# A change to a kernel

A Trainium2 kernel in raw Bass. Each change is traced through the code before it is run; then its result is given, and at the end why.

## The inputs

From the reference program:

~~~python
D_MODEL = 1024
BATCH = 1
SEQ = 512
DEPTH = 1
DEC_BATCH = 8
DEC_SEQ = 8
PAST_LEN = 1024
PAGE_SIZE = 128
C_CONV = 512
CONV_K = 31
N_HEADS = 8
N_KV = 2
HEAD_DIM = 64
HPG = N_HEADS // N_KV
CMP_BLOCK = 32
CMP_STRIDE = 16
CMP_RATIO = CMP_BLOCK // CMP_STRIDE
SEL_BLOCK = 64
N_SEL = 16
WINDOW = 512
Q_BLOCK = 128
ROPE_THETA = 10000.0
FORCE_BONUS = 1000.0
NEG_INF = -1e30
N_GROUPS = 4
EXP_PER_GROUP = 8
N_EXPERTS = N_GROUPS * EXP_PER_GROUP
TOP_K_IN_GROUP = 2
D_EXPERT = 128
EPS = 1e-6
KV_W = N_KV * HEAD_DIM
IN_SPLITS = (2 * C_CONV, N_HEADS * HEAD_DIM, KV_W, KV_W, KV_W, KV_W, KV_W, KV_W, 3 * N_HEADS, 2 * D_MODEL)
IN_COLS = sum(IN_SPLITS)
kernel_name = 'hybrid_conformer_nsa_hmoe_step'
~~~

The reference program's inputs, by name, type and shape:

~~~text
x_prompt: float32 [1, 512, 1024]
x_sample: float32 [8, 8, 1024]
cache_k_cmp: float32 [1, 80, 128, 2, 64]
cache_v_cmp: float32 [1, 80, 128, 2, 64]
cache_k_sel: float32 [1, 80, 128, 2, 64]
cache_v_sel: float32 [1, 80, 128, 2, 64]
state_k_win: float32 [1, 8, 512, 2, 64]
state_v_win: float32 [1, 8, 512, 2, 64]
state_conv: float32 [1, 8, 30, 512]
page_table: int32 [8, 8]
g_mix: float32 [1, 1024]
w_in: float32 [1, 1024, 4376]
w_dw: float32 [1, 31, 512]
b_dw: float32 [1, 512]
conv_norm_g: float32 [1, 512]
conv_norm_b: float32 [1, 512]
w_conv_out: float32 [1, 512, 1024]
w_ck1: float32 [1, 32, 64, 64]
b_ck1: float32 [1, 64]
w_ck2: float32 [1, 64, 64]
w_cv1: float32 [1, 32, 64, 64]
b_cv1: float32 [1, 64]
w_cv2: float32 [1, 64, 64]
w_nsa_out: float32 [1, 512, 1024]
w_o: float32 [1, 1024, 1024]
g_ffn: float32 [1, 1024]
w_rg: float32 [1, 1024, 4]
b_rg: float32 [1, 4]
w_re: float32 [1, 1024, 32]
b_re: float32 [1, 32]
w_gate: float32 [1, 32, 1024, 128]
w_up: float32 [1, 32, 1024, 128]
w_down: float32 [1, 32, 128, 1024]
g_final: float32 [1024]
~~~

## The kernel

This version passes the check below. Parts that the changes do not touch are left out, as marked.

~~~python
from contextlib import ExitStack
import numpy as np
import concourse.bass as bass
from concourse import mybir
F32 = mybir.dt.float32
BF16 = mybir.dt.bfloat16
I32 = mybir.dt.int32
U16 = mybir.dt.uint16
ALU = mybir.AluOpType
ACT = mybir.ActivationFunctionType
AX = mybir.AxisListType
P = 128
D = 1024
KD = D // P
SEQ, DB, DS = 512, 8, 8
NS_TOK = DB * DS
T = SEQ + NS_TOK
NT = (T + P - 1) // P
TS = [min(P, T - P * i) for i in range(NT)]
QT = SEQ // P
C = 512
# ... lines 22 to 24 left out
HD = 64
NKV = 2
HPG = 4
# ... lines 28 to 41 left out
NE = 32
# ... lines 43 to 65 left out
J_LN = J_S + (DB // 2) * S_PER
# ... lines 67 to 69 left out
J_RT = J_N2 + KD
J_POS = J_RT + 1
J_MOE = J_POS + 1
E_PER = 8
BR = 64
N_OVER = (2 * T - 1) // BR + 1
NBLK = NE + N_OVER
NPAIR = NBLK // 2
NUSUAL = NE // 2 + 3
MAX_OVER = 2 * T // BR
def build(nc, a):
    o = a["outs"]
    with ExitStack() as ctx:
        def sem(name):
            return ctx.enter_context(nc.semaphore(name))
        def sb(name, shape, dt=F32):
            return ctx.enter_context(nc.sbuf_tensor(name, shape, dt))
        ps = ctx.enter_context(nc.psum_tensor("ps", [P, SLOTS, 1024], F32))
        def slot(j):
            return ps[:, j % SLOTS, :]
# ... lines 90 to 93 left out
        def highest(eng, sems, wants):
            for s in range(SLOTS):
                mine = [c for slot_, c in wants if slot_ == s]
# ... lines 97 to 101 left out
        def claim(pe, j, it=None, per=0, after=()):
# ... lines 103 to 112 left out
        def give(ins, j):
            ins.then_inc(emptied[j % SLOTS], 1)
        class Steps:
            def __init__(self, eng, s):
                self.eng, self.s, self.n, self.base = eng, s, 0, None
            def do(self, ins):
                self.n += 1
                ins.then_inc(self.s, 1)
                self.sync()
            def mark(self, ins):
                self.n += 1
                ins.then_inc(self.s, 1)
# ... lines 125 to 147 left out
        ident = sb("ident", [P, P])
# ... lines 149 to 158 left out
        onesC = sb("onesC", [P, P])
        cosT = sb("cosT", [P, T])
        sinT = sb("sinT", [P, T])
        cosR = sb("cosR", [P, NT, 32])
# ... lines 163 to 168 stand in the diff
        cnb = sb("cnb", [P, CC])
        b1 = sb("b1", [HD, 2])
# ... lines 171 to 174 left out
        ss = sb("ss", [P, 3, 8])
        rs = sb("rs", [P, 3, 8])
        mhalf = sb("mhalf", [P, 8])
        dest = sb("dest", [P, NT, 2], I32)
        eid = sb("eid", [P, 2 * N_OVER], I32)
        ARENA = 13900
        arena = sb("arena", [P, ARENA])
        def cut(at, *shape, parts=P, base=None):
            base = arena[:, :] if base is None else base
            n = 1
            for x in shape:
                n *= x
            v = base[0:parts, at:at + n]
            if len(shape) == 2:
                v = v.rearrange("p (a b) -> p a b", b=shape[1])
            if len(shape) == 3:
                v = v.rearrange("p (a b c) -> p a b c", b=shape[1], c=shape[2])
            if len(shape) == 4:
                v = v.rearrange("p (a b c d) -> p a b c d", b=shape[1], c=shape[2], d=shape[3])
            return v
        k1, k2 = keep1[:, :], keep2[:, :]
        mg_flat = mgT[:, :, :].rearrange("p a b -> p (a b)")
# ... lines 197 to 203 left out
        xs = cut(0, NT, D)
# ... lines 205 to 254 left out
        xs2 = cut(0, NT, D, base=k1)
        wr = cut(0, KD, NR, base=mg_flat)
        lg = cut(288, NT, NR, base=mg_flat)
        brow = cut(632, NR, base=mg_flat)
# ... lines 259 to 265 stand in the diff
        tri = cut(7910, P, base=mg_flat)
        cv_flat = cv[:, :, :].rearrange("p a b -> p (a b)")
        ye = [cut(1024 * s, D, base=cv_flat) for s in range(2)]
        sil = [cut(2048 + P * s, P, base=cv_flat) for s in range(2)]
# ... lines 270 to 278 stand in the diff
        s_wkv = sem("s_wkv")
        s_wring = [sem(f"s_wring{s}") for s in range(4)]
        s_sq = sem("s_sq")
# ... lines 282 to 289 left out
        s_pads = sem("s_pads")
# ... lines 291 to 321 left out
        s_var = sem("s_var")
        s_merged = sem("s_merged")
# ... lines 324 to 331 stand in the diff
        s_dest = sem("s_dest")
        s_eid = sem("s_eid")
# ... lines 334 to 348 left out
        strides_of = {n: a[n].rearrange("l n (s r) g d -> (l n s) (r g d)", r=16) for n in ("cache_k_cmp", "cache_v_cmp")}
        quads_of = {n: a[n].rearrange("l n (s r) g d -> (l n s) (r g d)", r=4) for n in ("cache_k_sel", "cache_v_sel")}
# ... lines 351 to 356 stand in the diff
            (b1[:, 0:1], a["b_ck1"].rearrange("l e -> e l")),
            (b1[:, 1:2], a["b_cv1"].rearrange("l e -> e l")),
# ... lines 359 to 371 left out
        idx_loads += [(pidx[n * 32:(n + 1) * 32, DB // 2:], quad_pt[n:n + 1, :].to_broadcast([32, 2 * DB])) for n in range(4)]
        ALL_CONST = 16 * len(consts)
        firsts = [(ident[:, :], a["c_ident"]), (mhalf[:, :], a["c_mhalf"]), (gmix[:, :], a["g_mix"].rearrange("l (k p) -> p (l k)", p=P))]
# ... lines 375 to 385 stand in the diff
                    n = 2 * c + 1 - half
                    if n >= 4:
                        take(sp, J_GLU + n - 4)
                    col = U0 + half * C + c * P
# ... lines 390 to 393 left out
            with sp.Fori(0, 4) as it:
                for u in range(4):
                    take(sp, J_MG - 4 + u, it=it, per=4)
                    sp.dma_start(wring[u], w_in_v[:, :, bass.ds(it * (4 * P) + (MG0 + u * P), P)]).then_inc(s_wring[u], 16)
# ... lines 398 to 409 left out
            with sp.Fori(0, 2) as it:
                for u in range(2):
                    take(sp, J_Q + (u - 2) * Q_PER, it=it, per=2 * Q_PER)
                    for g in range(NKV):
                        sp.dma_start(wq[u][:, :, g * HD:(g + 1) * HD], wqv[:, :, g, bass.ds(it * 2 + u, 1), :].rearrange("p k c e -> p k (c e)")).then_inc(s_wq[u], 16)
            skw, svw = (a[n][0].rearrange("b (k r) g d -> r b k (g d)", r=P) for n in ("state_k_win", "state_v_win"))
            def others(it):
                take(sp, J_S - 10, it=it, per=S_PER)
                for b in range(2):
                    sp.dma_start(kwraw[:, b, :, :], skw[:, bass.ds(it * 2 + b, 1), :, :].rearrange("r b k c -> r (b k) c")).then_inc(s_kw, 16)
                take(sp, J_S - 1, it=it, per=S_PER)
                for b in range(2):
# ... lines 422 to 424 left out
                    sp.dma_start(vwin[:, b, :, :], svw[:, bass.ds(it * 2 + b, 1), :, :].rearrange("r b k c -> r (b k) c")).then_inc(s_vw, 16)
            sp.dma_start(a["xscratch"], a["c_zero"].to_broadcast([NBLK * BR, D])).then_inc(s_zero, 16)
            sp.dma_start(a["yscratch"][NUSUAL * P:, :], a["c_zero"].to_broadcast([(NPAIR - NUSUAL) * P, D])).then_inc(s_zero, 16)
# ... lines 428 to 439 left out
            sp.dma_start(gfin, a["g_final"].rearrange("(o n) -> o n", o=1).to_broadcast([P, D])).then_inc(s_gfin, 16)
            sp.wait_ge(s_merged, KD)
            with nc.allow_non_contiguous_dma(reason="a few columns"):
                sp.dma_start(wr[:, :, 0:NG], a["w_rg"][0].rearrange("(k p) n -> p k n", p=P)).then_inc(s_wr, 16)
            sp.dma_start(wr[:, :, NG:NR], a["w_re"][0].rearrange("(k p) n -> p k n", p=P)).then_inc(s_wr, 16)
            sp.dma_start(brow[:, 0:NG], a["b_rg"].to_broadcast([P, NG])).then_inc(s_wr, 16)
# ... lines 446 to 481 stand in the diff
                used = sp.value_load(eid[0:1, at(0)], min_val=0, max_val=NE)
                experts = [bass.ds(sp.value_load(eid[0:1, at(N_OVER + u)], min_val=0, max_val=NE - 1), 1) for u in range(2)]
                take(sp, j + 1, it=it, per=2 * E_PER)
                if rows is not None:
# ... lines 486 to 504 stand in the diff
                          (slice((q + 1) * P, (q + 2) * P), (q + 1) % 4) if q + 1 < NUSUAL else None)
            more = more_blocks(sp)
            with sp.If(more < NE):
# ... lines 508 to 514 stand in the diff
                    sp.dma_start(o["y_prompt"][0, i * P:(i + 1) * P, :], h[:, i, :]).then_inc(s_out, 16)
                else:
# ... lines 517 to 530 left out
        def on(t, i):
            return slice(0, TS[i])
        def scales(pool, st, n):
            pool.wait_ge(s_sq, NT * (n + 1))
# ... lines 535 to 550 left out
        def _(pool):
            st = Steps(pool, s_pool)
            nc.gpsimd.memset(ss[:, :, :], 1.0).then_inc(s_pads, 1)
            nc.gpsimd.memset(aP[:, :, 0:PAD], 0.0).then_inc(s_pads, 1)
# ... lines 555 to 558 left out
            for i in range(NT):
# ... lines 560 to 564 left out
                for g in range(NKV):
# ... lines 566 to 573 left out
                    ins = nc.gpsimd.tensor_tensor(y[:, :, g, 1, :], t0, t1, ALU.add)
# ... lines 575 to 610 left out
            for b in range(DB):
                src = a["gscratch"][b * DS:(b + 1) * DS, :].rearrange("t (h r) -> h t r", r=3)
# ... lines 613 to 620 left out
            for name, own, j0 in (("cache_k_cmp", o["k_cmp_p"], J_CMP), ("cache_v_cmp", o["v_cmp_p"], J_CMPV)):
                for r in range(DB // 2):
# ... lines 623 to 626 left out
                    pool.indirect_dma_start(raw[r % 2].rearrange("p a b -> p (a b)"), None, strides_of[name],
                                            bass.IndirectOffsetOnAxis(ap=gidx[:, r:r + 1], axis=0)).then_inc(s_raw[r % 2], 16)
                take(pool, j0 + 5)
                pool.dma_start(raw[0][0:STR_P, :, :], own[0, 0].rearrange("(s r) g d -> s r (g d)", r=16)).then_inc(s_raw[0], 16)
            def gather(name, dst, b, s):
                for half in range(2):
                    n = DB // 2 + 2 * b + half
                    pool.indirect_dma_start(dst[:, half * 4:(half + 1) * 4, :].rearrange("p a b -> p (a b)"), None, quads_of[name],
                                            bass.IndirectOffsetOnAxis(ap=gidx[:, n:n + 1], axis=0)).then_inc(s, 16)
# ... lines 636 to 641 left out
            for pair in range(DB // 2):
                J = J_S + S_PER * pair
                take(pool, J + 4 - S_PER)
                for s in range(2):
                    for g in range(NKV):
                        src = qs[:, s, :, pair * 2 * DS:(pair + 1) * 2 * DS].rearrange("p c (b t) -> p b c t", b=2)
                        dst = qbd[:, s, :, g * HPG * DS:(g + 1) * HPG * DS].rearrange("p b (c t) -> p b c t", t=DS)
# ... lines 649 to 651 left out
                nc.gpsimd.tensor_copy(kdyn[:, :, 2 * DS:2 * DS + HD], kcT[:, pair * 2 * HD:(pair + 1) * 2 * HD].rearrange("p (b n) -> p b n", b=2)).then_inc(s_qbd, 1)
                take(pool, J - 1, J - 2)
                nc.gpsimd.tensor_copy(vst[:, :, 2, :], vcS[:, pair * 2:(pair + 1) * 2, :]).then_inc(s_vst, 1)
# ... lines 655 to 662 left out
            pool.wait_ge(s_dest, 1)
            pool.wait_ge(s_xs, 2 * NT)
            for i in range(NT):
# ... lines 666 to 671 stand in the diff
                    pool.wait_ge(s_ye[s], 16 * ((NPAIR + 1 - s) // 2))
            for s in range(2):
                pool.wait_ge(s_ye[s], 16 * ((NUSUAL + 1 - s) // 2))
            for i in range(NT):
                for k in range(2):
                    pool.indirect_dma_start(got[k][on(h, i), i, :], None, a["yscratch"],
                                            bass.IndirectOffsetOnAxis(ap=dest[on(h, i), i, k:k + 1], axis=0)).then_inc(s_got[i], 16)
            scales(pool, st, 2)
        @block.scalar
        def _(act):
# ... lines 682 to 690 stand in the diff
                nc.scalar.activation(xs[on(xs, i), i, :], h[on(h, i), i, :], ACT.Square, accum_out=ss[on(ss, i), 0, i:i + 1]).then_inc(s_sq, 1)
# ... lines 692 to 697 stand in the diff
            for i in range(NT):
                result_of(act, J_KV + i)
                nc.scalar.activation(gates[on(kv, i), i, :], kv[on(kv, i), i, 6 * P:KVN], ACT.Sigmoid).then_inc(s_gates, 1)
# ... lines 701 to 760 left out
            with act.Fori(0, DB // 2) as it:
# ... lines 762 to 775 left out
                nc.scalar.activation(Ps[:, CMP0 - 2 * DS:CMP0 - DS], snew[:, 0:DS], ACT.Exp, bias=sv[:, 6:7], accum_out=sv[:, 10:11]).then_inc(s_exps, 1)
# ... lines 777 to 786 left out
            for c in range(CC):
# ... lines 788 to 791 left out
                nc.scalar.activation(sq[:, c, :], cv[:, c, :], ACT.Square).then_inc(s_sqd, 1)
# ... lines 793 to 797 left out
            for i in range(NT):
                result_of(act, J_WO + i)
                nc.scalar.activation(xs2[on(h, i), i, :], h[on(h, i), i, :], ACT.Square, accum_out=ss[on(h, i), 1, i:i + 1]).then_inc(s_sq, 1)
# ... lines 801 to 804 left out
            nc.scalar.activation(rt[:, 5, 0:NT * NG], rt[:, 5, 0:NT * NG], ACT.Exp).then_inc(s_ex, 1)
            act.wait_ge(s_sub, 2)
            nc.scalar.activation(rt[:, 12, 0:NT], rt[:, 12, 0:NT], ACT.Exp).then_inc(s_ex, 1)
            def activate(j, s, it=None):
                take(act, j + 1, it=it, per=E_PER)
                result_of(act, j + 1 - 8, it=it, per=E_PER)
                nc.scalar.activation(sil[s], slot(j + 1)[:, 0:P], ACT.Silu).then_inc(s_sil, 1)
            def results(j, s, stored, rows, it=None):
                act.wait_ge(s_ye[s], stored) if stored is not None else None
                for half in range(2):
                    take(act, j + 2 + half, it=it, per=E_PER)
# ... lines 816 to 843 stand in the diff
        @block.vector
        def _(dve):
# ... lines 846 to 848 left out
            for i in range(NT):
                r = on(h, i)
                V.tensor_scalar(xs[r, i, :], h[r, i, :], rs[r, 0, i:i + 1], None, ALU.mult).then_inc(s_xs, 1)
# ... lines 852 to 854 left out
            dve.wait_ge(s_pads, 2)
# ... lines 856 to 865 left out
            for c in range(CC):
                at = (c // 2) * 512 + (c % 2) * 240
# ... lines 868 to 876 left out
            for c in range(CC):
                for dst, src in ((cv[:, c, 0:SEQ], aP[:, c, 0:SEQ]),
                                 (cv[:, c, SEQ:T].rearrange("p (b t) -> p b t", t=DS), aS[:, c, :, 0:DS])):
                    V.tensor_scalar(dst, src, wdw[:, c, 0:1], bdw[:, c:c + 1], ALU.mult, ALU.add).then_inc(s_conv, 1)
# ... lines 881 to 886 left out
            for s, j0 in enumerate((J_CMP, J_CMPV)):
# ... lines 888 to 894 left out
                for g in range(NKV):
                    lo = slot(j0 + DB + 1)[0:HD, g * 512:(g + 1) * 512].rearrange("p (b n) -> p b n", b=DB)
# ... lines 897 to 911 left out
            with dve.Fori(0, HPG) as it:
# ... lines 913 to 920 left out
                for kind, qt, g in order:
# ... lines 922 to 931 left out
                    if kind == "O":
# ... lines 933 to 937 left out
                        for g2 in range(NKV):
                            at = otok[:, qt, g2 * HD:(g2 + 1) * HD]
# ... lines 940 to 942 left out
                            ins = V.scalar_tensor_tensor(at, slot(j)[:, 512 + g2 * HD:512 + (g2 + 1) * HD], cc(2), at, ALU.mult, ALU.add)
# ... lines 944 to 948 left out
            with dve.Fori(0, DB // 2) as it:
# ... lines 950 to 973 left out
                for hf in range(2):
                    sl = slot(J + 4)[:, hf * 512:(hf + 1) * 512].rearrange("p (r b n) -> p r b n", r=4, n=16)
                    dropped = imp[:, 4, hf * 8:(hf + 1) * 8].unsqueeze(1).unsqueeze(3).to_broadcast([P, 4, 8, 16])
                    ins = V.tensor_tensor(sl, sl, dropped, ALU.add)
# ... lines 978 to 998 left out
            for c in range(CC):
                ins = V.tensor_tensor(cv[:, c, :], cv[:, c, :], slot(J_LN)[:, 0:T], ALU.subtract)
# ... lines 1001 to 1042 left out
            v3 = lambda n, w: rt[:, n, 0:NT * w].rearrange("p (t w) -> p t w", w=w)
# ... lines 1044 to 1053 left out
            V.tensor_tensor(v3(5, NG), lgG, wide(gm, NG), ALU.subtract).then_inc(s_sub, 1)
# ... lines 1055 to 1060 left out
            V.tensor_tensor(rt[:, 12, 0:NT], rt[:, 4, 0:NT], rt[:, 3, 0:NT], ALU.subtract).then_inc(s_sub, 1)
# ... lines 1062 to 1069 left out
            first, second, either = v3(20, NE), v3(21, NE), v3(22, NE)
            for oh, out in ((oh1, first), (oh2, second)):
                st.do(V.tensor_tensor(by_e(out), gsel.unsqueeze(3).to_broadcast([P, NT, NG, EPG]),
                                      oh.unsqueeze(2).to_broadcast([P, NT, NG, EPG]), ALU.mult))
            V.tensor_tensor(either, first, second, ALU.add).then_inc(s_sub, 1)
# ... lines 1075 to 1086 stand in the diff
            n_over = rt[:, 23, 0:NE]
            st.do(V.tensor_reduce(n_over, over, AX.X, ALU.add))
            st.do(V.tensor_copy(run[0][:, 16:16 + NE], n_over))
            src = 0
            for step in (1, 2, 4, 8, 16):
# ... lines 1092 to 1154 stand in the diff
                st.do(V.scalar_tensor_tensor(h[r, i, :], got[0][r, i, :], rt[r, 15, i:i + 1], h[r, i, :], ALU.mult, ALU.add))
                V.scalar_tensor_tensor(h[r, i, :], got[1][r, i, :], rt[r, 16, i:i + 1], h[r, i, :], ALU.mult, ALU.add).then_inc(s_hy, 1)
# ... lines 1157 to 1162 left out
        def _(pe):
            mm = nc.tensor.matmul
            tr = nc.tensor.transpose
# ... lines 1166 to 1172 left out
            def project(j, weights, x, n_k, it=None, per=0):
                claim(pe, j, it, per)
                for lo, hi in ((0, 512), (512, T)):
                    for k in range(n_k):
                        last = mm(slot(j)[:, lo:hi], weights(k), x[:, k, lo:hi], start=k == 0, stop=k == n_k - 1)
                fill(last, j)
# ... lines 1179 to 1185 stand in the diff
            for i in range(NT):
                j = J_KV + i
# ... lines 1188 to 1203 left out
            for c in range(CC):
                for half in range(2):
                    at = (c // 2) * 512 + (c % 2) * 240 + half * 120
# ... lines 1207 to 1214 left out
                result_of(pe, J_GLU + 2 * c + 1)
            for c in range(CC):
# ... lines 1217 to 1222 stand in the diff
                    project(J_MG + u, lambda k: wring[u][:, k, :], xT, KD, it, 4)
            for s, j0 in enumerate((J_CMP, J_CMPV)):
# ... lines 1225 to 1430 left out
            for i in range(NT):
                for k in range(KD):
                    last = mm(slot(J_RT)[on(h, i), i * NR:(i + 1) * NR], xT[:, k, i * P:i * P + TS[i]], wr[:, k, :], start=k == 0, stop=k == KD - 1)
# ... lines 1434 to 1494 stand in the diff
           "w_re b_re w_gate w_up w_down g_final").split()
KVP, KVS = (1, 1, SEQ, NKV, HD), (1, DB, DS, NKV, HD)
OUTS = [("y_prompt", (1, SEQ, D)), ("y_sample", (DB, DS, D)),
# ... lines 1498 to 1544 left out
def kernel(**inputs):
# ... lines 1546 to 1554 left out
    args["gscratch"] = nc.dram_tensor("gscratch", (NS_TOK, 3 * NH), F32).ap()
# ... lines 1556 to 1559 left out
~~~

## The check

Each version is built for the chip and then run in the instruction-level simulator with its race detector on. The run must end, and the outputs must be finite and agree with the reference within bounds. A version can fail by a data race, a semaphore race, a deadlock, NaN or inf, wrong values, a read of memory that it has not written, or a refusal by the build. The simulator fills memory that was never written with NaN and refuses most reads of bytes that still belong to an earlier tile.

## Change 1, to the kernel above

~~~diff
--- before.py
+++ after.py
@@ -163,6 +163,7 @@
         sinR = sb("sinR", [P, NT, 32])
         gmix = sb("gmix", [P, KD])
         gffn = sb("gffn", [P, KD])
+        gffn2 = sb("gffn2", [P, KD])
         wdw = sb("wdw", [P, CC, TAPS])
         bdw = sb("bdw", [P, CC])
         cng = sb("cng", [P, CC])
@@ -259,7 +260,7 @@
         N_CIDX = NG + EPG + NE + N_OVER + MAX_OVER
         cidx = cut(670, N_CIDX, base=mg_flat)
         rt = cut(780, 26, NT * NE, base=mg_flat)
-        place = cut(4940, (NT + 1) * NE, base=mg_flat)
+        place = cut(8050, 2 * NT * NE, base=mg_flat)
         grid = cut(5140, NE * max(N_OVER, MAX_OVER), base=mg_flat)
         run = [cut(5760 + 48 * s, 16 + NE, base=mg_flat) for s in range(2)]
         xeT = [cut(5860 + 1024 * s, KD, P, base=mg_flat) for s in range(2)]
@@ -270,9 +271,9 @@
         xe = [cut(1024 * s, D, base=k2) for s in range(3)] + [cut(0, D, base=oT_flat)]
         hid = [cut(1024 + P * s, P, base=oT_flat) for s in range(2)]
         got = [cut(0, NT, D, base=k1), cut(0, NT, D)]
-        wgate = [cut(3072 * s, KD, P) for s in range(4)]
-        wup = [cut(3072 * s + 1024, KD, P) for s in range(4)]
-        wdn = [cut(3072 * s + 2048, D) for s in range(4)]
+        wgate = [cut(6144 * s, 2, KD, P) for s in range(2)]
+        wup = [cut(6144 * s + 2048, 2, KD, P) for s in range(2)]
+        wdn = [cut(6144 * s + 4096, 2, D) for s in range(2)]
         s_first = sem("s_first")
         s_const = sem("s_const")
         s_x = sem("s_x")
@@ -324,8 +325,8 @@
         s_wr = sem("s_wr")
         s_sub = sem("s_sub")
         s_ex = sem("s_ex")
-        s_we = [sem(f"s_we{s}") for s in range(4)]
-        s_wd = [sem(f"s_wd{s}") for s in range(4)]
+        s_we = [sem(f"s_we{s}") for s in range(2)]
+        s_wd = [sem(f"s_wd{s}") for s in range(2)]
         s_sil = sem("s_sil")
         s_hid = sem("s_hid")
         s_zero = sem("s_zero")
@@ -351,6 +352,7 @@
         rows = lambda t: t[0].rearrange("b r g d -> (b r) (g d)")
         consts = [
             (gffn[:, :], a["g_ffn"].rearrange("l (k p) -> p (l k)", p=P)),
+            (gffn2[:, :], a["g_ffn"].rearrange("l (p k) -> (l p) k", p=P)),
             (bdw[:, :], a["b_dw"].rearrange("l (c p) -> p (l c)", p=P)),
             (cng[:, :], a["conv_norm_g"].rearrange("l (c p) -> p (l c)", p=P)),
             (cnb[:, :], a["conv_norm_b"].rearrange("l (c p) -> p (l c)", p=P)),
@@ -375,11 +377,15 @@
         def more_blocks(eng):
             n = 2 * NUSUAL - NE
             return eng.value_load(eid[0:1, n:n + 1], min_val=0, max_val=NE)
+        def loads(p, per):
+            late = max(0, p - NE // 2 + 2) // 2
+            return 16 * per * (p // 2 + 1 + late)
         @block.sync
         def _(sp):
             for i in range(QT):
                 sp.dma_start(h[:, i, :], a["x_prompt"][0, i * P:(i + 1) * P, :]).then_inc(s_x, 16)
             sp.dma_start(h[0:NS_TOK, QT, :], a["x_sample"].rearrange("b t d -> (b t) d")).then_inc(s_x, 16)
+            sp.wait_ge(s_x, 16 * NT)
             sp.dma_start(wkv, w_in_v[:, :, KV0:KV0 + KVN]).then_inc(s_wkv, 16)
             for c in range(CC):
                 for half in (1, 0):
@@ -446,36 +452,38 @@
             sp.dma_start(brow[:, NG:NR], a["b_re"].to_broadcast([P, NE])).then_inc(s_wr, 16)
             sp.dma_start(tri, a["c_tri"]).then_inc(s_wr, 16)
             sp.dma_start(cidx, a["c_idx"].to_broadcast([P, N_CIDX])).then_inc(s_wr, 16)
-            def block_weights(u, e):
-                sp.dma_start(wgate[u], a["w_gate"][0, e].rearrange("e (k p) f -> p (e k) f", p=P)).then_inc(s_we[u], 16)
-                sp.dma_start(wup[u], a["w_up"][0, e].rearrange("e (k p) f -> p (e k) f", p=P)).then_inc(s_we[u], 16)
-            def block_downs(u, e):
-                sp.dma_start(wdn[u], a["w_down"][0, e].rearrange("e f n -> f (e n)")).then_inc(s_wd[u], 16)
+            def pair_gates_ups(s, experts):
+                for w, name in ((wgate, "w_gate"), (wup, "w_up")):
+                    for at, e in experts:
+                        sp.dma_start(w[s][:, at, :, :].rearrange("p e k f -> p e (k f)"), a[name][0, e].rearrange("e (p k) f -> p e (k f)", p=P)).then_inc(s_we[s], 16)
+            def pair_downs(s, experts):
+                for at, e in experts:
+                    sp.dma_start(wdn[s][:, at, :], a["w_down"][0, e].rearrange("e f n -> f e n")).then_inc(s_wd[s], 16)
+            BOTH = slice(0, 2)
+            one_by_one = lambda experts: [(slice(u, u + 1), e) for u, e in enumerate(experts)]
             def load_rows(at, s):
                 sp.dma_start(xe[s], a["xscratch"][at, :]).then_inc(s_xe[s], 16)
             def pair_weights(s, experts, j=None, rows=None, it=None):
                 if j is not None:
                     take(sp, j + 1, it=it, per=2 * E_PER)
                     load_rows(*rows)
-                for u in range(2):
-                    block_weights(2 * s + u, experts[u])
+                pair_gates_ups(s, experts)
                 if j is not None:
                     take(sp, j + 3, it=it, per=2 * E_PER)
-                for u in range(2):
-                    block_downs(2 * s + u, experts[u])
+                pair_downs(s, experts)
             take(sp, J_WO + NT - 1)
             for p in range(2):
-                pair_weights(p, [slice(2 * p + u, 2 * p + u + 1) for u in range(2)])
+                pair_weights(p, [(BOTH, slice(2 * p, 2 * p + 2))])
             sp.wait_ge(s_scat, 16 * 2 * NT)
             for p in range(3):
                 load_rows(slice(p * P, (p + 1) * P), p)
             trips = NE // 8 - 1
             with sp.Fori(0, trips) as it:
                 for p in range(4):
-                    pair_weights(p % 2, [bass.ds(it * 8 + (2 * p + u + 4), 1) for u in range(2)], J_MOE + 4 * p,
+                    pair_weights(p % 2, [(BOTH, bass.ds(it * 8 + (2 * p + 4), 2))], J_MOE + 4 * p,
                                  (bass.ds(it * (4 * P) + (p + 3) * P, P), (p + 3) % 4), it)
             for p in range(4 * trips + 2, NE // 2):
-                pair_weights(p % 2, [slice(2 * p + u, 2 * p + u + 1) for u in range(2)], J_MOE + 4 * (p - 2),
+                pair_weights(p % 2, [(BOTH, slice(2 * p, 2 * p + 2))], J_MOE + 4 * (p - 2),
                              (slice((p + 1) * P, (p + 2) * P), (p + 1) % 4))
             sp.wait_ge(s_eid, 2)
             def over_pair(s, at, j, rows, it=None):
@@ -486,19 +494,15 @@
                     load_rows(*rows)
                 sp.nop(nofuse=True)
                 with sp.If(used < NE):
-                    for u in range(2):
-                        block_weights(2 * s + u, experts[u])
+                    pair_gates_ups(s, one_by_one(experts))
                 with sp.Else():
-                    for u in range(2):
-                        sp.sem_inc(s_we[2 * s + u], 32)
+                    sp.sem_inc(s_we[s], 64)
                 take(sp, j + 3, it=it, per=2 * E_PER)
                 sp.nop(nofuse=True)
                 with sp.If(used < NE):
-                    for u in range(2):
-                        block_downs(2 * s + u, experts[u])
+                    pair_downs(s, one_by_one(experts))
                 with sp.Else():
-                    for u in range(2):
-                        sp.sem_inc(s_wd[2 * s + u], 16)
+                    sp.sem_inc(s_wd[s], 32)
             for q in range(NE // 2, NUSUAL):
                 p = q - NE // 2
                 over_pair(p % 2, lambda x: slice(2 * p + x, 2 * p + x + 1), J_MOE + 4 * (q - 2),
@@ -508,7 +512,7 @@
                 for q in range(NUSUAL, NPAIR):
                     experts = [bass.ds(sp.value_load(eid[0:1, n:n + 1], min_val=0, max_val=NE - 1), 1)
                                for n in range(N_OVER + 2 * q - NE, N_OVER + 2 * q - NE + 2)]
-                    pair_weights(q % 2, experts, J_MOE + 4 * (q - 2), (slice(q * P, (q + 1) * P), q % 4))
+                    pair_weights(q % 2, one_by_one(experts), J_MOE + 4 * (q - 2), (slice(q * P, (q + 1) * P), q % 4))
             for i in range(NT):
                 sp.wait_ge(s_final, i + 1)
                 if i < QT:
@@ -666,6 +670,7 @@
                 for k in range(2):
                     pool.indirect_dma_start(a["xscratch"], bass.IndirectOffsetOnAxis(ap=dest[on(h, i), i, k:k + 1], axis=0),
                                             xs2[on(h, i), i, :], None).then_inc(s_scat, 16)
+            pool.wait_ge(s_eid, 2)
             more = more_blocks(pool)
             with pool.If(more < NE):
                 for s in range(2):
@@ -682,9 +687,6 @@
             for dst, src in firsts:
                 with nc.allow_non_contiguous_dma(reason="small vectors, once"):
                     act.dma_start(dst, src).then_inc(s_first, 16)
-            for dst, src in consts:
-                with nc.allow_non_contiguous_dma(reason="small vectors, once"):
-                    act.dma_start(dst, src).then_inc(s_const, 16)
             act.wait_ge(s_x, 16 * NT)
             act.wait_ge(s_pads, 1)
             for i in range(NT):
@@ -692,6 +694,9 @@
             for k in range(1, KD, 2):
                 take(act, J_NORM + k)
                 give(nc.scalar.activation(xT[:, k, :], slot(J_NORM + k)[:, 0:T], ACT.Copy, scale=gmix[:, k:k + 1]), J_NORM + k)
+            for dst, src in consts:
+                with nc.allow_non_contiguous_dma(reason="small vectors, once"):
+                    act.dma_start(dst, src).then_inc(s_const, 16)
             for i in range(NT):
                 take(act, J_KV + i)
                 give(nc.scalar.activation(kv[on(kv, i), i, :], slot(J_KV + i)[on(kv, i), 0:KVN], ACT.Copy), J_KV + i)
@@ -816,28 +821,24 @@
                     give(nc.scalar.activation(ye[s][:, half * 512:(half + 1) * 512], slot(j + 2 + half)[:, 0:512], ACT.Copy), j + 2 + half)
                 result_of(act, j + 2, j + 3, it=it, per=E_PER)
                 act.dma_start(a["yscratch"][rows, :], ye[s]).then_inc(s_ye[s], 16)
-            activate(J_MOE, 0)
+            def pair(p):
+                activate(J_MOE + 4 * p, p % 2)
+                results(J_MOE + 4 * p, p % 2, 16 * (p // 2) if p > 1 else None, slice(p * P, (p + 1) * P))
             for p in range(2):
-                activate(J_MOE + 4 * (p + 1), (p + 1) % 2)
-                results(J_MOE + 4 * p, p, None, slice(p * P, (p + 1) * P))
-            loops = (NUSUAL - 3) // 2
+                pair(p)
+            loops = (NUSUAL - 2) // 2
             with act.Fori(0, loops) as it:
                 for u in range(2):
-                    activate(J_MOE + 4 * (u + 3), (u + 1) % 2, it)
+                    activate(J_MOE + 4 * (u + 2), u, it)
                     results(J_MOE + 4 * (u + 2), u, it * 16 + 16, bass.ds(it * (2 * P) + (u + 2) * P, P), it)
             for p in range(2 + 2 * loops, NUSUAL):
-                if p + 1 < NUSUAL:
-                    activate(J_MOE + 4 * (p + 1), (p + 1) % 2)
-                results(J_MOE + 4 * p, p % 2, 16 * (p // 2), slice(p * P, (p + 1) * P))
+                pair(p)
             act.wait_ge(s_eid, 2)
             act.wait_ge(s_zero, 32)
             more = more_blocks(act)
             with act.If(more < NE):
-                activate(J_MOE + 4 * NUSUAL, NUSUAL % 2)
                 for p in range(NUSUAL, NPAIR):
-                    if p + 1 < NPAIR:
-                        activate(J_MOE + 4 * (p + 1), (p + 1) % 2)
-                    results(J_MOE + 4 * p, p % 2, 16 * (p // 2), slice(p * P, (p + 1) * P))
+                    pair(p)
             for i in range(NT):
                 act.wait_ge(s_hy, i + 1)
                 nc.scalar.activation(got[0][on(h, i), i, :], h[on(h, i), i, :], ACT.Square, accum_out=ss[on(h, i), 2, i:i + 1]).then_inc(s_sq, 1)
@@ -1075,12 +1076,17 @@
             st.do(V.memset(run[0], 0.0))
             st.do(V.memset(run[1], 0.0))
             take(dve, J_POS)
-            give(V.tensor_scalar(place, slot(J_POS)[:, 0:(NT + 1) * NE], float(C), None, ALU.mult), J_POS)
+            give(V.tensor_scalar(place, slot(J_POS)[:, 0:2 * NT * NE], float(C), None, ALU.mult), J_POS)
             result_of(dve, J_POS)
             c0 = NG + EPG
             e_row, blocks, limits = cidx[:, c0:c0 + NE], cidx[:, c0 + NE:c0 + NE + N_OVER], cidx[:, c0 + NE + N_OVER:N_CIDX]
-            before = place[:, 0:NT * NE].rearrange("p (t e) -> p t e", e=NE)
-            total = place[:, NT * NE:(NT + 1) * NE]
+            before = place[:, 0:NT * NE]
+            tile_ends = place[:, NT * NE:2 * NT * NE]
+            for i in range(1, NT):
+                n = slice(i * NE, (i + 1) * NE)
+                st.do(V.tensor_tensor(tile_ends[:, n], tile_ends[:, n], tile_ends[:, (i - 1) * NE:i * NE], ALU.add))
+            total = tile_ends[:, (NT - 1) * NE:]
+            st.do(V.tensor_tensor(before[:, NE:], before[:, NE:], tile_ends[:, 0:(NT - 1) * NE], ALU.add))
             cells = lambda n, w: grid[:, 0:n * w].rearrange("p (n w) -> p n w", w=w)
             over = cells(NE, MAX_OVER)
             st.do(V.tensor_tensor(over, total.unsqueeze(2).to_broadcast([P, NE, MAX_OVER]), limits.unsqueeze(1).to_broadcast([P, NE, MAX_OVER]), ALU.is_gt))
@@ -1092,63 +1098,61 @@
                 st.do(V.tensor_tensor(run[1 - src][:, 16:16 + NE], run[src][:, 16:16 + NE], run[src][:, 16 - step:16 - step + NE], ALU.add))
                 src = 1 - src
             ends = run[src][:, 16:16 + NE]
+            shift = rt[:, 25, 0:NE]
+            st.do(V.tensor_tensor(shift, ends, n_over, ALU.subtract))
+            st.do(V.tensor_scalar(shift, shift, float(BR), float(BR * (NE - 1)), ALU.mult, ALU.add))
+            st.do(V.tensor_tensor(shift, shift, e_row, ALU.subtract))
+            both = rt[:, 20:22, 0:NT * NE].rearrange("p c x -> p (c x)")
+            prod = rt[:, 0:2, 0:NT * NE].rearrange("p c x -> p (c x)")
+            prod_t = prod.rearrange("p (t e) -> p t e", e=NE)
+            at, row, jump = rt[:, 6, 0:2 * NT], rt[:, 7, 0:2 * NT], rt[:, 8, 0:2 * NT]
+            st.do(V.tensor_tensor(prod.rearrange("p (c x) -> p c x", c=2), both.rearrange("p (c x) -> p c x", c=2),
+                                  before.unsqueeze(1).to_broadcast([P, 2, NT * NE]), ALU.mult))
+            st.do(V.tensor_reduce(at, prod_t, AX.X, ALU.add))
+            for out, by_expert in ((row, e_row), (jump, shift)):
+                st.do(V.tensor_tensor(prod_t, both.rearrange("p (t e) -> p t e", e=NE), by_expert.unsqueeze(1).to_broadcast([P, 2 * NT, NE]), ALU.mult))
+                st.do(V.tensor_reduce(out, prod_t, AX.X, ALU.add))
+            st.do(V.tensor_tensor(row, row, at, ALU.add))
+            st.do(V.scalar_tensor_tensor(jump, at, float(BR), jump, ALU.is_ge, ALU.mult))
+            V.tensor_tensor(dest[:, :, :].rearrange("p a b -> p b a"), row.rearrange("p (b a) -> p b a", b=2),
+                            jump.rearrange("p (b a) -> p b a", b=2), ALU.add).then_inc(s_dest, 1)
             owner = cells(N_OVER, NE)
             st.do(V.tensor_tensor(owner, ends.unsqueeze(1).to_broadcast([P, N_OVER, NE]), blocks.unsqueeze(2).to_broadcast([P, N_OVER, NE]), ALU.is_le))
             owners = rt[:, 24, 0:N_OVER]
             st.do(V.tensor_reduce(owners, owner, AX.X, ALU.add))
             V.tensor_copy(eid[:, 0:N_OVER], owners).then_inc(s_eid, 1)
             V.tensor_scalar(eid[:, N_OVER:], owners, float(NE - 1), None, ALU.min).then_inc(s_eid, 1)
-            shift = rt[:, 25, 0:NE]
-            st.do(V.tensor_tensor(shift, ends, n_over, ALU.subtract))
-            st.do(V.tensor_scalar(shift, shift, float(BR), float(BR * (NE - 1)), ALU.mult, ALU.add))
-            st.do(V.tensor_tensor(shift, shift, e_row, ALU.subtract))
-            for k, mine in enumerate((first, second)):
-                at, row, jump = rt[:, 6, 0:NT], rt[:, 0, 0:NT], rt[:, 1, 0:NT]
-                prod = v3(5, NE)
-                st.do(V.tensor_tensor(prod, mine, before, ALU.mult))
-                st.do(V.tensor_reduce(at, prod, AX.X, ALU.add))
-                st.do(V.tensor_tensor(prod, mine, e_row.unsqueeze(1).to_broadcast([P, NT, NE]), ALU.mult))
-                st.do(V.tensor_reduce(row, prod, AX.X, ALU.add))
-                st.do(V.tensor_tensor(prod, mine, shift.unsqueeze(1).to_broadcast([P, NT, NE]), ALU.mult))
-                st.do(V.tensor_reduce(jump, prod, AX.X, ALU.add))
-                st.do(V.tensor_tensor(row, row, at, ALU.add))
-                st.do(V.scalar_tensor_tensor(jump, at, float(BR), jump, ALU.is_ge, ALU.mult))
-                ins = V.tensor_tensor(dest[:, :, k], row, jump, ALU.add)
-                if k == 0:
-                    st.do(ins)
-                else:
-                    ins.then_inc(s_dest, 1)
             def put_rows(j, s, it=None, used=True):
                 take(dve, *([j, j - 7] if used else [j]), it=it, per=E_PER)
-                g = gffn[:, :].unsqueeze(2).to_broadcast([P, KD, P])
+                g = gffn2[:, :].unsqueeze(2).to_broadcast([P, KD, P])
                 give(V.tensor_tensor(xeT[s], slot(j).rearrange("p (k c) -> p k c", c=P), g, ALU.mult), j)
             def gate_up(j, s, n_sil, it=None, used=True):
                 take(dve, *([j + 1, j - 5] if used else [j + 1]), it=it, per=E_PER)
                 dve.wait_ge(s_sil, n_sil)
                 give(V.tensor_tensor(hid[s], slot(j + 1)[:, 512:512 + P], sil[s], ALU.mult), j + 1)
-            put_rows(J_MOE, 0, used=False)
-            put_rows(J_MOE + 4, 1, used=False)
-            gate_up(J_MOE, 0, 1, used=False)
             for p in range(2):
+                put_rows(J_MOE + 4 * p, p, used=False)
+            for p in range(2):
+                gate_up(J_MOE + 4 * p, p, p + 1, used=False)
                 put_rows(J_MOE + 4 * (p + 2), p)
-                gate_up(J_MOE + 4 * (p + 1), 1 - p, p + 2, used=p > 0)
             loops = (NUSUAL - 4) // 2
             with dve.Fori(0, loops) as it:
                 for u in range(2):
+                    gate_up(J_MOE + 4 * (u + 2), u, it * 2 + (u + 3), it)
                     put_rows(J_MOE + 4 * (u + 4), u, it)
-                    gate_up(J_MOE + 4 * (u + 3), 1 - u, it * 2 + (u + 4), it)
-            for p in range(2 + 2 * loops, NUSUAL - 1):
+            for p in range(2 + 2 * loops, NUSUAL):
+                gate_up(J_MOE + 4 * p, p % 2, p + 1)
                 if p + 2 < NUSUAL:
                     put_rows(J_MOE + 4 * (p + 2), p % 2)
-                gate_up(J_MOE + 4 * (p + 1), 1 - p % 2, p + 2)
             dve.wait_ge(s_eid, 2)
             more = more_blocks(dve)
             with dve.If(more < NE):
-                for p in range(NUSUAL - 2, NPAIR - 1):
+                for p in (NUSUAL, NUSUAL + 1):
+                    put_rows(J_MOE + 4 * p, p % 2)
+                for p in range(NUSUAL, NPAIR):
+                    gate_up(J_MOE + 4 * p, p % 2, p + 1)
                     if p + 2 < NPAIR:
                         put_rows(J_MOE + 4 * (p + 2), p % 2)
-                    if p + 1 >= NUSUAL:
-                        gate_up(J_MOE + 4 * (p + 1), 1 - p % 2, p + 2)
             for i in range(NT):
                 r = on(h, i)
                 dve.wait_ge(s_got[i], 32)
@@ -1179,7 +1183,6 @@
             pe.wait_ge(s_first, 16 * len(firsts))
             pe.wait_ge(s_xs, NT)
             norm_transposes(J_NORM, xs)
-            pe.wait_ge(s_const, ALL_CONST)
             for k in range(KD - 4, KD):
                 result_of(pe, J_NORM + k)
             pe.wait_ge(s_wkv, 16)
@@ -1217,6 +1220,7 @@
                 tr(slot(J_CSO)[0:PAD, c * P:(c + 1) * P], aP[:, c, SEQ:SEQ + PAD], ident[:, :])
                 last = tr(slot(J_CSO)[0:NS_TOK, C + c * P:C + (c + 1) * P], anew[:, c, :], ident[:, :])
             fill(last, J_CSO)
+            pe.wait_ge(s_const, ALL_CONST)
             with pe.Fori(0, 4) as it:
                 for u in range(4):
                     pe.wait_ge(s_wring[u], it * 16 + 48)
@@ -1434,61 +1438,54 @@
             fill(last, J_RT)
             pe.wait_ge(s_sub, 3)
             claim(pe, J_POS)
-            chosen = lambda i: rt[on(h, i), 22, i * NE:(i + 1) * NE]
-            for i in range(NT + 1):
-                out = slot(J_POS)[:, i * NE:(i + 1) * NE]
-                for b in range(min(i + 1, NT)):
-                    weights = tri if b == i else onesC[:, :]
-                    last = mm(out, weights[on(h, b), :], chosen(b), start=b == 0, stop=b == min(i, NT - 1))
+            for weights, at in ((tri, 0), (onesC[:, :], NT * NE)):
+                for r, lo, hi in ((slice(0, P), 0, QT * NE), (on(h, QT), QT * NE, NT * NE)):
+                    last = mm(slot(J_POS)[:, at + lo:at + hi], weights[r, :], rt[r, 22, lo:hi], start=True, stop=True)
             fill(last, J_POS)
             def turn(j, s, n_x, it=None):
                 pe.wait_ge(s_xe[s], n_x)
                 claim(pe, j, it, 2 * E_PER)
                 for k in range(KD):
-                    last = tr(slot(j)[:, k * P:(k + 1) * P], xe[s][:, k * P:(k + 1) * P], ident[:, :])
+                    last = tr(slot(j)[:, k * P:(k + 1) * P], xe[s].rearrange("c (p k) -> c p k", k=KD)[:, :, k], ident[:, :])
                 fill(last, j)
             def gates_ups(j, s, n_w, it=None):
                 claim(pe, j + 1, it, 2 * E_PER, after=(j,))
+                pe.wait_ge(s_we[s], n_w)
                 for u in range(2):
-                    pe.wait_ge(s_we[2 * s + u], n_w)
                     for w, at in ((wgate, 0), (wup, 512)):
                         for k in range(KD):
-                            last = mm(slot(j + 1)[:, at + u * BR:at + (u + 1) * BR], w[2 * s + u][:, k, :], xeT[s][:, k, u * BR:(u + 1) * BR],
+                            last = mm(slot(j + 1)[:, at + u * BR:at + (u + 1) * BR], w[s][:, u, k, :], xeT[s][:, k, u * BR:(u + 1) * BR],
                                       start=k == 0, stop=k == KD - 1)
                 fill(last, j + 1)
             def downs(j, s, n_w, it=None):
                 for half in range(2):
                     claim(pe, j + 2 + half, it, 2 * E_PER, after=(j + 1,) if half == 0 else ())
+                    if half == 0:
+                        pe.wait_ge(s_wd[s], n_w)
                     for u in range(2):
-                        if half == 0:
-                            pe.wait_ge(s_wd[2 * s + u], n_w)
                         last = mm(slot(j + 2 + half)[u * BR:(u + 1) * BR, 0:512], hid[s][:, u * BR:(u + 1) * BR],
-                                  wdn[2 * s + u][:, half * 512:(half + 1) * 512], start=True, stop=True)
+                                  wdn[s][:, u, half * 512:(half + 1) * 512], start=True, stop=True)
                     fill(last, j + 2 + half)
-            turn(J_MOE, 0, 16)
-            turn(J_MOE + 4, 1, 16)
-            gates_ups(J_MOE, 0, 32)
             def step(p, j, it, n_x, n_w, n_d):
+                gates_ups(j, p % 2, n_w, it)
                 if n_x is not None:
                     turn(j + 8, (p + 2) % 4, n_x, it)
-                if n_w is not None:
-                    gates_ups(j + 4, (p + 1) % 2, n_w, it)
                 downs(j, p % 2, n_d, it)
-            loops = (NUSUAL - 2) // 4
+            def steps(p0, p1):
+                for p in range(p0, p1):
+                    step(p, J_MOE + 4 * p, None, 16 * ((p + 2) // 4 + 1) if p + 2 < p1 else None, loads(p, 2), loads(p, 1))
+            for p in range(2):
+                turn(J_MOE + 4 * p, p, 16)
+            loops = NE // 8
             with pe.Fori(0, loops) as it:
                 for u in range(4):
-                    step(u, J_MOE + 4 * u, it, it * 16 + 16 * ((u + 2) // 4 + 1), it * 64 + 32 * ((u + 1) // 2 + 1), it * 32 + 16 * (u // 2 + 1))
-            def steps(p0, p1):
-                for p in range(p0, p1):
-                    step(p, J_MOE + 4 * p, None, 16 * ((p + 2) // 4 + 1) if p + 2 < p1 else None,
-                         32 * ((p + 1) // 2 + 1) if p + 1 < p1 else None, 16 * (p // 2 + 1))
+                    step(u, J_MOE + 4 * u, it, it * 16 + 16 * ((u + 2) // 4 + 1), it * 64 + 32 * (u // 2 + 1), it * 32 + 16 * (u // 2 + 1))
             steps(4 * loops, NUSUAL)
             pe.wait_ge(s_eid, 2)
             more = more_blocks(pe)
             with pe.If(more < NE):
                 for p in (NUSUAL, NUSUAL + 1):
                     turn(J_MOE + 4 * p, p % 4, 16 * (p // 4 + 1))
-                gates_ups(J_MOE + 4 * NUSUAL, NUSUAL % 2, 32 * (NUSUAL // 2 + 1))
                 steps(NUSUAL, NPAIR)
 WEIGHTS = ("x_prompt x_sample cache_k_cmp cache_v_cmp cache_k_sel cache_v_sel state_k_win state_v_win state_conv page_table g_mix "
            "w_in w_dw b_dw conv_norm_g conv_norm_b w_conv_out w_ck1 b_ck1 w_ck2 w_cv1 b_cv1 w_cv2 w_nsa_out w_o g_ffn w_rg b_rg "
~~~

### Trace

1. Hunks in order.
   - `gffn2` [P, 8] is added.
   - `place` moves to 8050 in `mg_flat` with 2\*NT\*NE columns.
   - `wgate`, `wup`, `wdn` become two pair buffers. `s_we`, `s_wd` shrink from 4 to 2.
   - A const load for `gffn2` is added, with the helper `loads` and `sp.wait_ge(s_x, 16 * NT)`.
   - Expert loads become pair loads in (p k) row order. The over-pair increments become 64 and 32.
   - Pool gains `wait_ge(s_eid, 2)`.
   - The ACT const DMAs move behind the norm evacuations, and PE's `s_const` wait moves behind `J_CSO`.
   - ACT, DVE and PE reorder the MoE pipeline.
   - The routing arithmetic is batched over both choices, and J_POS becomes four matmuls.

2. Sizes. T=576, NT=5, NE=32, N_OVER=MAX_OVER=18, NPAIR=25, NUSUAL=19. `rt` covers 780..4940. `grid` covers 5140..5716. `run` covers 5760..5856. `xeT` covers 5860..7908. `tri` covers 7910..8038. `place` covers 8050..8370, so no printed cut overlaps it. Is `mg_flat` that long? The declaration is left out. There are 16 J_MG jobs of T columns, which would give 9216, and `tri` already lies far into that range. The old contents are dead there, since `tri` and `wr` are loaded over both ends after `s_merged`. The arena needs 2\*6144=12288 of 13900, the same range as before. `gffn2` adds 32 bytes per partition.

3. J_POS. The first matmul uses `tri[0:128]` with chosen columns 0..128 and writes columns 0..128. The second uses `tri[0:64]` with columns 128..160. The ones pair writes 160..288 and 288..320. All 320 fp32 columns are in one 2 KiB bank. Does a later `start=True` damage an earlier group? The Trainium skill's PSUM page says `first_mm` clears bits and not data. Each group is one matmul on its own columns, so nothing remains to accumulate. Every output covers 128 partitions, so DVE reads written data.

4. Prefixes. For i=1..4, `tile_ends[i] += tile_ends[i-1]`, each under `st.do`, which increments and syncs. `total` is tile 4's slice. `before[:, 32:160] += tile_ends[0:128]` adds the counts of all earlier tiles to the within-tile count. This equals the old triangular sum plus the ones sums, with the same scale C.

5. Batched routing. `rt` has row width 160, so rows 20:22 flatten to 320 contiguous values and rows 0:2 hold `prod`. Reducing [P, 10, 32] gives ten values in order (choice, tile). `dest` viewed as p b a receives `row` viewed with b=2, so choice b and tile a match. Do rows 0, 1, 6, 7, 8 still hold something live? The final combine reads rows 15 and 16, and this block reads 20, 21, 23, 24 and 25; none is overwritten. What left-out lines keep in 7 or 8 cannot be seen, but the printed later reads name neither. `shift` is computed before use. `owner` reuses `grid` only after `n_over` was reduced from `over`.

6. Pool. `s_dest` now fires before `eid` is written. The only pool read of `eid` is `more_blocks(pool)`, and the added `pool.wait_ge(s_eid, 2)` stands before it. The other engines already wait for 2.

7. Layout. Gate and up weights now put row p\*8+k at partition p, block k. `turn` transposes `xe[s]` viewed "c (p k) -> c p k" at k, so partition p of block k holds column p\*8+k. `gffn2` is "(l p) k", the same index. The contraction sums the same 1024 products. `xscratch` rows hold `xs2` before gain, so one gain is applied as before. `w_down` keeps f on partitions. Every SBUF-side view keeps partitions in dim 0.

8. Load counts. A `BOTH` pair gives `s_we` 32 and `s_wd` 16; a late pair gives 64 and 32 in the DMA arm and in the `Else` arm alike. `loads(14,2)` = 32\*8 = 256, eight early pairs. `loads(15,2)`: late = 1//2 = 0, so 256. `loads(16,2)` = 32\*(9+1) = 320 = 256+64. `loads(17,2)` = 320. `loads(18,2)` = 32\*12 = 384. `loads(24,2)` = 32\*18 = 576 = 256+5\*64. The down counts are half. In the PE loop of 4 trips, it=3, u=3 gives 192+64 = 256 and 96+32 = 128, both right. Its last turn is pair 17 with n_x 48+32 = 80, five loads of `xe[1]`, also right. The last trip of sp's loop reads experts up to 27, then pairs 14 and 15 read 28..31.

9. Could a next pair's increments satisfy an older wait? sp reissues `s_we[s]` only after `take(sp, j + 1)` of pair p-2, whose matmuls followed PE's wait. `s_wd[s]` follows `take(sp, j + 3)` in the same way. That take also protects the weight bytes.

10. Pipeline order. PE: turn 0, turn 1, gates 0, turn 2, downs 0, gates 1, turn 3, downs 1. DVE: put 0, put 1, gate_up 0, put 2, gate_up 1, put 3. ACT: activate p, results p. Turn 2 needs put 1; downs 0 needs gate_up 0; gates 1 needs put 1 and gate_up 0. Every dependency precedes its consumer, so no cycle appears. `put_rows(p+2)` takes j-7, which is gates p, before overwriting `xeT`. `gate_up(p)` takes j-5, which is the last downs of p-2, before overwriting `hid`. `activate(p)` awaits gate_up p-2 before overwriting `sil`.

11. Trip ends. The DVE loop runs 7 trips: pairs 2..15, with sil counts 3..16, and puts up to 17. The tail does 16, 17, 18 and puts 18. ACT runs 8 trips: pairs 2..17, then 18, with `it * 16 + 16` = 16\*(p//2). In the extra branch DVE puts 19 and 20. sp loads row 20 after gates 18, which PE has already issued, so PE's turn 20 is not blocked. ACT reads bank 0 of slot j+1 and DVE bank 1; `emptied` comes from DVE after `s_sil`, so both reads precede the next claim.

12. Constants. Between KV and J_CSO, does a consumer depend on the PE `s_const` wait? The `gmix` and `ident` reads belong to `firsts`, under `s_first`. The rotary tables, `wdw` and `bdw` are read by Pool and DVE at points whose preceding waits are left out. Printed matmuls and transposes before the moved wait use `ident`, `xs`, `aP`, `anew`, `xT` and weight buffers. The DVE lines before the norm evacuations are partly left out as well, so neither a lost ordering nor a cycle can be shown. `gffn2` is read long after PE's moved wait, through J_MOE fills. The new `s_x` wait on sp only awaits DMAs that sp has already issued.

13. Weighing. Layout, counts, hazards and the extra branch all close on printed lines. The riskiest new access is the early reading of constants by Pool or DVE after PE's wait moved; what is printed shows no such unordered read. Among the visible changes the tightest is the `xeT` overwrite, closed by `take(dve, *([j, j - 7] ...))`. The forecast is a pass, with the remaining doubt on the hidden `s_const` waits.

Verdict before the run: it passes the check (chance of passing: 75 in 100).

### Result

The version passed the check.

## Why change 1 passed

A near version read memory that it had not written, or went out of bounds:

~~~text
RuntimeError: Attempt to read data for sbuf tensor eid (id: 51) accessed memory that's uninitialized
~~~

From that version to this one (the hunks that bear on the fault; 7 others are left out):

~~~diff
--- before.py
+++ after.py
@@ -671,4 +671,5 @@
                     pool.indirect_dma_start(a["xscratch"], bass.IndirectOffsetOnAxis(ap=dest[on(h, i), i, k:k + 1], axis=0),
                                             xs2[on(h, i), i, :], None).then_inc(s_scat, 16)
+            pool.wait_ge(s_eid, 2)
             more = more_blocks(pool)
             with pool.If(more < NE):
~~~

The new DVE order exposes `eid` to the pool queue. `s_dest` is now incremented before `owner`, `owners` and the two writes of `eid` are issued. In the kernel before change 1 those writes stood ahead of the last `dest` instruction. There, pool's `pool.wait_ge(s_dest, 1)` also kept its later read of `eid` behind them, through DVE order.

Now pool can pass that wait, issue its scatters and reach `more_blocks(pool)`, a `value_load` of `eid`, while DVE is still computing `owners`. The added `pool.wait_ge(s_eid, 2)` closes this. Its count of 2 is met only when both `V.tensor_copy(eid[:, 0:N_OVER], owners)` and the write of `eid[:, N_OVER:]` have completed. Waiting on `s_eid` before the first read of `eid` is the rule in this kernel, taken from the code. The simulator's refusal to read unwritten memory is stated in the check.

In the printed hunk the near version lacks exactly this line, and its message says that `eid` was read uninitialized. The message names no reader. Pool is the likely one, because sp, ACT, DVE and PE each wait for `s_eid` 2 before their printed reads. Change 1 also reorders the MoE pipeline and moves the constant loads and the `s_const` wait, but no printed line of those parts writes `eid` or reads it ahead of a wait for `s_eid` 2.

On a chip. No chip run of this version is shown, and a pass in the simulator leaves that open.

The trace in hindsight. The forecast was right. Step 6 decided it: `s_dest` now fires before `eid` is written, and the added wait stands before pool's read. Recounts of steps 8 and 11 hold: 256, 320, 384 and 576 for the gate loads, 80 for `xe[1]`, seven DVE trips and eight ACT trips.

Step 2 is false where it says "`tri` and `wr` are loaded over both ends": `tri` ends at 8038, below `place` at 8050..8370 and below the 9216 columns that the step itself infers.

Steps 2, 5 and 12 rested partly on left-out lines: the length of `mg_flat`, the users of `rt` rows 7 and 8, and the waits before the early constant reads. The pass settles these for the simulator on the tested input. Whether that input took the `more < NE` branch is not shown.

To carry over. When a change moves a semaphore increment ahead of other writes on the same engine, list every reader that relied on that increment for those later writes, and check that each still waits for an increment that covers those writes.
